# Mixer: how the new convolution-state rows reach DRAM (event order, PSUM bank plan and the life of the U buffer)

A Trainium2 kernel in raw Bass, reviewed for correctness before it was run.

## The reference

~~~python
import math
import jax, jax.numpy as jnp
from jax import lax
import numpy as np
D_MODEL = 1024
BATCH = 1
SEQ = 256
DEPTH = 1
DEC_BATCH = 8
DEC_SEQ = 1
PAST_LEN = 2048
PAGE_SIZE = 128
D_CONV = D_MODEL
CONV_W = 3
N_RET_HEADS = 4
RET_DK = D_MODEL // N_RET_HEADS
RET_DV = 2 * RET_DK
RET_QK = N_RET_HEADS * RET_DK
RET_VDIM = N_RET_HEADS * RET_DV
RET_CHUNK = 128
ROPE_BASE = 10000.0
N_EXPERTS = 32
TOP_K = 4
D_FF = D_MODEL
SWIGLU_ALPHA = 1.702
SWIGLU_LIMIT = 7.0
EXPERT_BLOCK = 128
NORM_EPS = 1e-5
SPLIT_WIDTHS = (D_CONV, D_CONV, D_CONV, RET_QK, RET_QK, RET_VDIM, RET_VDIM, D_MODEL, D_MODEL)
N_IN_COLS = sum(SPLIT_WIDTHS)
kernel_name = "hybrid_conv_retention_moe_step"
def rmsnorm(x, g):
    x32 = x.astype(jnp.float32)
    y = x32 * lax.rsqrt(jnp.mean(x32 * x32, axis=-1, keepdims=True) + NORM_EPS)
    return (y * g.astype(jnp.float32)).astype(x.dtype)
def rotary(x, pos):
    half = x.shape[-1] // 2
    inv = ROPE_BASE ** (-jnp.linspace(0.0, 1.0, half, dtype=jnp.float32))
    ang = pos.astype(jnp.float32)[:, None] * inv[None, :]
    cos = jnp.cos(ang)[None, :, None, :]
    sin = jnp.sin(ang)[None, :, None, :]
    x32 = x.astype(jnp.float32)
    x1, x2 = x32[..., :half], x32[..., half:]
    return jnp.concatenate([x1 * cos - x2 * sin, x1 * sin + x2 * cos], axis=-1)
def retention_chunkwise(q, k, v, s0):
    B, L, H, DK = q.shape
    DV = v.shape[-1]
    C = math.gcd(L, RET_CHUNK)
    n = L // C
    log_g = jnp.log1p(-jnp.exp2(-5.0 - jnp.arange(H, dtype=jnp.float32)))
    pos = jnp.arange(C, dtype=jnp.float32)
    diff = pos[:, None] - pos[None, :]
    decay_mask = jnp.where(diff >= 0, jnp.exp(jnp.maximum(diff, 0.0)[None] * log_g[:, None, None]), 0.0)
    q_decay = jnp.exp((pos + 1.0)[None, :] * log_g[:, None])[..., None]
    k_decay = jnp.exp((C - 1.0 - pos)[None, :] * log_g[:, None])[..., None]
    chunk_decay = jnp.exp(C * log_g)[:, None, None]
    def to_chunks(t):
        return t.reshape(B, n, C, H, t.shape[-1]).transpose(1, 0, 3, 2, 4)
    qc, kc, vc = to_chunks(q), to_chunks(k), to_chunks(v.astype(jnp.float32))
    def step(S, inp):
        qb, kb, vb = inp
        scores = jnp.einsum('bhqd,bhkd->bhqk', qb, kb) * decay_mask
        intra = jnp.einsum('bhqk,bhkv->bhqv', scores, vb)
        cross = jnp.einsum('bhqd,bhdv->bhqv', qb * q_decay, S)
        S_new = chunk_decay * S + jnp.einsum('bhkd,bhkv->bhdv', kb * k_decay, vb)
        return S_new, intra + cross
    s_final, out = lax.scan(step, s0.astype(jnp.float32), (qc, kc, vc))
    out = out.transpose(1, 0, 3, 2, 4).reshape(B, L, H, DV)
    return out, s_final.astype(s0.dtype)
def short_conv(u, buf, w):
    L = u.shape[1]
    full = jnp.concatenate([buf.astype(u.dtype), u], axis=1)
    y = w[0] * full[:, 0:L]
    for i in range(1, CONV_W):
        y = y + w[i] * full[:, i:i + L]
    return y, full[:, -(CONV_W - 1):]
def mixer(xn, pos, conv_buf, ret_state, w_in, conv_w, w_a, w_b, w_o):
    B, L, _ = xn.shape
    proj = jnp.einsum('bld,dc->blc', xn, w_in)
    idx = [int(i) for i in np.cumsum(SPLIT_WIDTHS)[:-1]]
    cb, cc, ch, q, k, v, g, ga, gb = jnp.split(proj, idx, axis=-1)
    conv_out, conv_new = short_conv(cc * ch, conv_buf, conv_w)
    o_a = jnp.einsum('blc,cd->bld', cb * conv_out, w_a)
    qh = rotary(q.reshape(B, L, N_RET_HEADS, RET_DK), pos)
    kh = rotary(k.reshape(B, L, N_RET_HEADS, RET_DK), pos) * (RET_DK ** -0.5)
    vh = v.reshape(B, L, N_RET_HEADS, RET_DV)
    r, ret_new = retention_chunkwise(qh, kh, vh, ret_state)
    r = r * lax.rsqrt(jnp.mean(r * r, axis=-1, keepdims=True) + NORM_EPS)
    r = (jax.nn.silu(g.astype(jnp.float32)) * r.reshape(B, L, RET_VDIM)).astype(xn.dtype)
    o_b = jnp.einsum('blv,vd->bld', r, w_b)
    merged = jax.nn.sigmoid(ga) * o_a + jax.nn.sigmoid(gb) * o_b
    return jnp.einsum('bld,de->ble', merged, w_o), conv_new, ret_new
def expert_ffn(xb, w1, b1, w2, b2):
    h = xb @ w1 + b1
    gate, up = h[:, :D_FF], h[:, D_FF:]
    gate = jnp.minimum(gate, SWIGLU_LIMIT)
    up = jnp.clip(up, -SWIGLU_LIMIT, SWIGLU_LIMIT)
    glu = gate * jax.nn.sigmoid(SWIGLU_ALPHA * gate)
    return ((up + 1.0) * glu) @ w2 + b2
def moe_ffn(x, w_router, b_router, w_e1, b_e1, w_e2, b_e2):
    shp = x.shape
    xt = x.reshape(-1, D_MODEL)
    T = xt.shape[0]
    logits = xt.astype(jnp.float32) @ w_router.astype(jnp.float32) + b_router.astype(jnp.float32)
    top_vals, top_idx = lax.top_k(logits, TOP_K)
    gates = jax.nn.softmax(top_vals, axis=-1)
    TK = T * TOP_K
    flat_e = top_idx.reshape(TK)
    order = jnp.argsort(flat_e, stable=True)
    sorted_e = flat_e[order]
    counts = jnp.zeros((N_EXPERTS,), jnp.int32).at[flat_e].add(1)
    padded = (counts + EXPERT_BLOCK - 1) // EXPERT_BLOCK * EXPERT_BLOCK
    pad_end = jnp.cumsum(padded)
    pad_start = pad_end - padded
    start = jnp.cumsum(counts) - counts
    dest = pad_start[sorted_e] + jnp.arange(TK, dtype=jnp.int32) - start[sorted_e]
    n_blocks = -(-TK // EXPERT_BLOCK) + N_EXPERTS
    rows = n_blocks * EXPERT_BLOCK
    token_of = (order // TOP_K).astype(jnp.int32)
    row_token = jnp.zeros((rows,), jnp.int32).at[dest].set(token_of)
    block_expert = jnp.minimum(
        jnp.searchsorted(pad_end, jnp.arange(n_blocks, dtype=jnp.int32) * EXPERT_BLOCK, side='right'),
        N_EXPERTS - 1).astype(jnp.int32)
    xb = xt[row_token].reshape(n_blocks, EXPERT_BLOCK, D_MODEL)
    def run_block(args):
        blk, e = args
        return expert_ffn(blk, w_e1[e], b_e1[e], w_e2[e], b_e2[e])
    yb = lax.map(run_block, (xb, block_expert)).reshape(rows, D_MODEL)
    y_assign = yb[dest] * gates.reshape(TK)[order][:, None].astype(x.dtype)
    y = jnp.zeros((T, D_MODEL), x.dtype).at[token_of].add(y_assign.astype(x.dtype))
    return y.reshape(shp)
def layer(x, pos, conv_buf, ret_state, norm1, w_in, conv_w, w_a, w_b, w_o,
          norm2, w_router, b_router, w_e1, b_e1, w_e2, b_e2):
    m, conv_new, ret_new = mixer(rmsnorm(x, norm1), pos, conv_buf, ret_state, w_in, conv_w, w_a, w_b, w_o)
    h = x + m
    h = h + moe_ffn(rmsnorm(h, norm2), w_router, b_router, w_e1, b_e1, w_e2, b_e2)
    return h, conv_new, ret_new
def setup_inputs(seed: int = 0) -> dict:
    key = jax.random.key(seed)
    ks = jax.random.split(key, 20)
    f32 = jnp.float32
    nrm = lambda k, s, sc: jax.random.normal(k, s, f32) * sc
    return {
        "x_prompt": nrm(ks[0], (BATCH, SEQ, D_MODEL), 1.0),
        "x_sample": nrm(ks[1], (DEC_BATCH, DEC_SEQ, D_MODEL), 1.0),
        "state_conv": nrm(ks[2], (DEPTH, DEC_BATCH, CONV_W - 1, D_CONV), 0.5),
        "state_ret": nrm(ks[3], (DEPTH, DEC_BATCH, N_RET_HEADS, RET_DK, RET_DV), 0.1),
        "norm1": 1.0 + nrm(ks[4], (DEPTH, D_MODEL), 0.02),
        "w_in": nrm(ks[5], (DEPTH, D_MODEL, N_IN_COLS), D_MODEL ** -0.5),
        "conv_w": nrm(ks[6], (DEPTH, CONV_W, D_CONV), CONV_W ** -0.5),
        "w_a": nrm(ks[7], (DEPTH, D_CONV, D_MODEL), D_CONV ** -0.5),
        "w_b": nrm(ks[8], (DEPTH, RET_VDIM, D_MODEL), RET_VDIM ** -0.5),
        "w_o": nrm(ks[9], (DEPTH, D_MODEL, D_MODEL), D_MODEL ** -0.5),
        "norm2": 1.0 + nrm(ks[10], (DEPTH, D_MODEL), 0.02),
        "w_router": nrm(ks[11], (DEPTH, D_MODEL, N_EXPERTS), D_MODEL ** -0.5),
        "b_router": nrm(ks[12], (DEPTH, N_EXPERTS), 0.01),
        "w_e1": nrm(ks[13], (DEPTH, N_EXPERTS, D_MODEL, 2 * D_FF), D_MODEL ** -0.5),
        "b_e1": nrm(ks[14], (DEPTH, N_EXPERTS, 2 * D_FF), 0.02),
        "w_e2": nrm(ks[15], (DEPTH, N_EXPERTS, D_FF, D_MODEL), D_FF ** -0.5),
        "b_e2": nrm(ks[16], (DEPTH, N_EXPERTS, D_MODEL), 0.02),
        "norm_f": 1.0 + nrm(ks[17], (D_MODEL,), 0.02),
    }
def reference(x_prompt, x_sample, state_conv, state_ret, norm1, w_in, conv_w, w_a, w_b, w_o,
              norm2, w_router, b_router, w_e1, b_e1, w_e2, b_e2, norm_f):
    B, L = x_prompt.shape[0], x_prompt.shape[1]
    pos_p = jnp.arange(L, dtype=jnp.int32)
    pos_s = PAST_LEN + jnp.arange(x_sample.shape[1], dtype=jnp.int32)
    h_p, h_s = x_prompt, x_sample
    conv_p_l, ret_p_l, conv_s_l, ret_s_l = [], [], [], []
    for l in range(DEPTH):
        conv0 = jnp.zeros((B, CONV_W - 1, D_CONV), x_prompt.dtype)
        ret0 = jnp.zeros((B, N_RET_HEADS, RET_DK, RET_DV), state_ret.dtype)
        h_p, cp, rp = layer(h_p, pos_p, conv0, ret0, norm1[l], w_in[l], conv_w[l], w_a[l], w_b[l], w_o[l],
                            norm2[l], w_router[l], b_router[l], w_e1[l], b_e1[l], w_e2[l], b_e2[l])
        h_s, cs, rs = layer(h_s, pos_s, state_conv[l], state_ret[l], norm1[l], w_in[l], conv_w[l], w_a[l],
                            w_b[l], w_o[l], norm2[l], w_router[l], b_router[l], w_e1[l], b_e1[l], w_e2[l], b_e2[l])
        conv_p_l.append(cp); ret_p_l.append(rp); conv_s_l.append(cs); ret_s_l.append(rs)
    y_prompt = rmsnorm(h_p, norm_f)
    y_sample = rmsnorm(h_s, norm_f)
    conv_prompt = jnp.stack(conv_p_l)
    ret_prompt = jnp.stack(ret_p_l)
    conv_sample = jnp.stack(conv_s_l)
    ret_sample = jnp.stack(ret_s_l)
    return (y_prompt, y_sample, conv_prompt, ret_prompt, conv_sample, ret_sample)
_drawn_inputs = setup_inputs
def setup_inputs(seed=0):
    import zlib
    import numpy as np
    out = dict(_drawn_inputs(seed))
    spreads = {}
    factors = {'b_router': 2.813, 'b_e1': 5.501, 'b_e2': 6.277, 'norm_f': 2.87}
    for name, (base, spread) in spreads.items():
        noise = np.random.default_rng([zlib.crc32(name.encode()), seed]).standard_normal(out[name].shape)
        drawn = base * np.exp(spread * noise) if base else spread * noise
        out[name] = __import__('jax').numpy.asarray(drawn.astype(out[name].dtype))
    for name, factor in factors.items():
        out[name] = (out[name] * factor).astype(out[name].dtype)
    return out
~~~

## The kernel before

This version passed the check below.

Parts that the change does not touch are left out, as marked.

~~~python
import concourse.bass as bass
from concourse import mybir
from contextlib import ExitStack
import numpy as np
F32 = mybir.dt.float32
BF16 = mybir.dt.bfloat16
I32 = mybir.dt.int32
ALU = mybir.AluOpType
ACT = mybir.ActivationFunctionType
AX = mybir.AxisListType
D = 1024
LP = 256
NS = 8
T = LP + NS
TT = 3
ROWS = (128, 128, NS)
KD = D // 128
H = 4
DK = D // H
DV = 2 * DK
NV = DV // 128
PAST = 2048
E = 32
TOP = 4
SLOTS = 64
PAIRS = E // 2
MAX_ROUNDS = -(-T // SLOTS)
ALPHA = 1.702
LIMIT = 7.0
EPS = 1e-5
PRIMED = 1
ADDS = 5
ADD_BANKS = (3, 6, 7, 4, 2)
TURN_BANKS = (5, 3)
Y_BANKS = (4, 2)
ADD_TILES = ((0, 0), (0, 1), (1, 0), (1, 1))
TILE_ORDER = (2, 0, 1)
SPLITS = ((0, 2, 0, D), (0, 0, 0, D), (1, 2, 0, D), (1, 0, 0, D),
          (0, 1, 0, D // 2), (0, 1, D // 2, D), (1, 1, 0, D // 2), (1, 1, D // 2, D))
RANKED = 4096.0
RING = 12
CH = 2048
MIXER_CHUNKS = 5 * RING
# ... lines 44 to 46 left out
PAIR_CHUNKS = 2 * (W1_CHUNKS + W2_CHUNKS)
WIDE = W1_KS * 2 * D
SLOT_CHUNKS = WIDE // CH
RING_SLOTS = RING // SLOT_CHUNKS
WIDE_SLOTS = RING_SLOTS + 2
USES = 2 * PAIR_CHUNKS // WIDE_SLOTS
FIRST_ORDER = (0, 1, 2, 3, 6, 4, 5, 7, 8, 9, 10, 11)
COUNTED = PAIR_CHUNKS - 4
C_ID = 0
C_TRI = C_ID + 128
C_KDEC = C_TRI + 128
C_SLOT = C_KDEC + 2 * H
C_THR = C_SLOT + SLOTS
C_PICK = C_THR + MAX_ROUNDS
C_COS = C_PICK + E + 2
C_SIN, C_COSK, C_SINK = C_COS + T, C_COS + 2 * T, C_COS + 3 * T
C_MASK = C_COS + 4 * T
N_CONST = C_MASK + H * LP
TABLE_PARTS = (0, C_COS, C_MASK, N_CONST)
W_CB, W_CC, W_CH, W_Q, W_K, W_V, W_G, W_GA, W_GB = (0, 1024, 2048, 3072, 4096, 5120, 7168, 9216, 10240)
# ... lines 67 to 130 left out
def laid_out_experts(inputs):
# ... lines 132 to 136 left out
    return out
def along_partitions(rows):
    return np.ascontiguousarray(rows.T.reshape(KD, 128, len(rows)).transpose(1, 0, 2))
def laid_out_rows(inputs):
    return along_partitions(np.concatenate((inputs["state_conv"][0].reshape(2 * NS, D), inputs["conv_w"][0],
# ... lines 142 to 146 left out
PROJ_BANKS = 3
RS_BANK, TURN_BANK, SUM_BANK = 3, 4, 5
DEFERRED = (2, 3)
STEP_EVERY = 6.2
VALUES_TO_STEP = 18.0
CONV_ORDER = (("cc", 0), ("ch", 0), ("cc", 1), ("cb", 0), ("ch", 1))
def mixer_order():
    main = []
    def proj(name, work=3.6):
        main.extend([(("proj", name, j), work) for j in range(4)])
    for h in range(H):
        if h % 2 == 0:
            proj(("q", h // 2))
            proj(("k", h // 2))
        main.extend([(("v", h, 2), 2.2), (("vs", h), 0.0), (("v", h, 0), 7.0), (("qs", h), 0.0), (("kt", h), 0.5),
                     (("sc", h), 1.4), (("v", h, 1), 7.0)])
        proj(("g", h))
        main.append((("out", h), 2.7))
        main.append((("save", h), 0.0) if h in DEFERRED else (("st", h), 3.6))
    turned = []
    for n, g in CONV_ORDER + (("ga", 0), ("cb", 1)):
        proj((n, g))
        if turned:
            main.insert(len(main) - 2, turned.pop())
        if n == "ch":
            main.append((("taps", g), 0.0))
            turned.append((("ct", g), 0.5))
    order, due, held, summed, ends = [], [], [], [], []
    now, last, n = 0.0, 0.0, 0
    values_at = {}
    for event, work in main:
        order.append(event)
        now += work
        if event[0] == "vs":
            values_at[event[1]] = now
        if work < 2.0:
            continue
        if ends:
            order.append(ends.pop(0))
        if summed:
            order.append(("step", summed[0]))
            if summed[0] % NS == NS - 1:
                ends += [(what, summed[0] // NS) for what in ("rsT", "sqr", "ss")]
            summed.pop()
        if held:
            summed.append(held.pop())
        if due:
            order.append(("dot", due[0]))
            held.append(due.pop())
        if n < H * NS and n // NS in values_at and now - values_at[n // NS] > VALUES_TO_STEP \
                and now - last >= STEP_EVERY:
            order.append(("prep", n))
            due.append(n)
            n += 1
            last = now
            now += 0.6
    assert n == H * NS and not due and not held and not summed and not ends
    order += [("proj", ("ga", 1), j) for j in range(4)]
    for name in ("wa", "gb", "wb"):
        for g in range(2):
            order += [("proj", (name, g), j) for j in range(4)]
    at = {e: i for i, e in enumerate(order)}
    assert len(at) == len(order)
    assert at["ss", H - 2] < at["proj", ("ga", 0), 0]
    for h in range(H - 2):
        assert at["ss", h] < at["proj", ("g", h + 2), 0] and at["rsT", h] < at["qs", h + 2]
    return order
def bank_plan(order):
    count, plan = [0] * 8, {}
    def use(name, bank):
        count[bank] += 1
        plan[name] = (bank, count[bank])
    use("x_sums", SUM_BANK)
    n = 0
    for event in order:
        what, *which = event
        if what in ("proj", "v"):
            use(event, n % PROJ_BANKS)
            n += 1
        elif what == "step" and which[0] % NS == 0:
            use(("rs", which[0] // NS), RS_BANK)
        elif what in ("rsT", "kt"):
            use(event, TURN_BANK)
        elif what in ("sc", "ss"):
            use(event, SUM_BANK)
        elif what in ("out", "st"):
            use((what, which[0], 0), 6)
            use((what, which[0], 1), 7)
        elif what == "ct":
            use(event, TURN_BANK)
    use(("wo", 2, 0), 4)
    for t in range(2):
        for c in range(2):
            use(("wo", t, c), 2 * t + c)
    use(("hT", 2, 0), 0)
    for n, (t, g) in enumerate([(0, 0), (0, 1), (1, 0), (1, 1)]):
        use(("hT", t, g), 5 + n % 3)
    use("logits", 1)
    use("last_logits", 6)
    use("rank", 2)
    use("count", 1)
    for i, h in enumerate(DEFERRED):
        use(("st", h, 0), (0, 3)[i])
        use(("st", h, 1), (4, 2)[i])
    return plan, count
def build(nc, a, o):
    order = mixer_order()
    plan, uses = bank_plan(order)
    ctx = ExitStack()
    with ctx:
        def sb(name, shape, dt=F32):
            return ctx.enter_context(nc.sbuf_tensor(name, shape, dt))
        def sem(name):
            return ctx.enter_context(nc.semaphore(name))
# ... lines 261 to 273 left out
        def view(at, *dims):
# ... lines 275 to 277 left out
            if len(dims) == 2:
                v = v.rearrange("p (a b) -> p a b", a=dims[0])
            if len(dims) == 3:
                v = v.rearrange("p (a b c) -> p a b c", a=dims[0], b=dims[1])
            return v
# ... lines 283 to 293 left out
        v_sb = view(11872, 2, DV)
        values = [v_sb, v_sb, v_sb, view(14000, 2, DV)]
        vs_sb = view(12896, 128)
        ktok = view(13024, 2, DK)
        sc = view(13536, 384)
        st = view(14000, 2, DV)
        sq = view(15100, NV, T)
        rinv = view(16160, T)
        rq = view(16424, 2, DV)
        one_col = view(21576, 63)
        qv = view(21640, 2, 2 * NS)
        ks = view(17448, 2, 2 * NS)
        S = [view(17480 + 1024 * n, 2, DV) for n in range(3)]
        vb = [view(20552 + 512 * n, DV) for n in range(2)]
        cc = view(8704, 4, T)
        U = view(9760, 4, T + 2)
        cv = view(10824, 4, T)
        aT = view(11880, KD, T)
        ctok = view(14000, D)
        merged = view(6592, KD, T)
        gas = merged
        gbs = view(8704, KD, T)
        xn2 = [view(0, D), cst[:, C_COS:C_COS + D], view(1024, D)]
        hT = view(8704, KD, T)
        ws = view(0, D)
        route = view(19168, 20, E)
        squares2 = [view(10816, D), view(10816 + 3 * D // 2, D), view(18144, D)]
        xp = view(10816, 3 * 2 * D // 2).bitcast(BF16).rearrange("p (t n d) -> p t n d", n=3, t=2)
        v_kept = [view(15072, 2, DV), view(16096, 2, DV)]
        k_kept = [view(17120, 2, DK), view(17632, 2, DK)]
        st_kept = [cst[:, C_COS + at:C_COS + at + D].rearrange("p (k v) -> p k v", k=2) for at in (D, 0)]
        xps = view(13888, D // 2).bitcast(BF16)
        P = view(2048, TT * 2 * SLOTS // 2).bitcast(BF16).rearrange("p (t s) -> p t s", s=SLOTS)
        Pg = view(14400, TT * 2, SLOTS)
        pick = view(2240, SLOTS).bitcast(BF16).rearrange("p (e s) -> p e s", e=2)
        xgT = view(0, KD, 128)
        gcl = view(1024, 2, 512)
# ... lines 331 to 336 left out
        ysb = view(18144, D)
        pgT = view(21344, LP + 32)
        n2b = cst[:, C_COS + D:C_COS + 2 * D]
        b2 = view(17148, D)
# ... lines 341 to 355 left out
        psum = [ctx.enter_context(nc.psum_tensor(f"bank{n}", [128, 512], F32)) for n in range(8)]
# ... lines 357 to 363 left out
        v_kept_dram = nc.dram_tensor("v_kept", (len(DEFERRED), 128, 2, DV), F32, kind="Internal").ap()
        k_kept_dram = nc.dram_tensor("k_kept", (len(DEFERRED), 128, 2, DK), F32, kind="Internal").ap()
        v_dram = nc.dram_tensor("v_decode", (H, NS, DV), F32, kind="Internal").ap()
# ... lines 367 to 416 left out
        block = ctx.enter_context(nc.Block())
        def fill(pe, name):
            bank, n = plan[name]
            if n > 1:
                pe.wait_ge(emptied[bank], n - 1)
            return psum[bank]
        def fills(ins, name):
            ins.then_inc(filled[plan[name][0]], 1)
        def read(eng, name):
            bank, n = plan[name]
            eng.wait_ge(filled[bank], n)
            return psum[bank]
        def empties(ins, name):
            ins.then_inc(emptied[plan[name][0]], 1)
        def was_read(eng, name):
            bank, n = plan[name]
            eng.wait_ge(emptied[bank], n)
        def was_filled(eng, name):
            bank, n = plan[name]
            eng.wait_ge(filled[bank], n)
# ... lines 437 to 440 left out
        def _(sp):
# ... lines 442 to 450 left out
            def load_first(j, n):
                c = slice(512 * j, 512 * (j + 1))
                sp.dma_start(ring[:, n, c], w_mixer[n][:, c]).then_inc(first_w[j][n] if j < 3 else chunk[n], 16)
            sp.dma_start(par[:, :, :], a["rows"]).then_inc(par_in, 16)
            load_raw(0)
            load_first(0, 0)
# ... lines 457 to 535 left out
            sp.dma_start(nfb, a["norm_f"].rearrange("(o n) -> o n", o=1).to_broadcast([128, D])).then_inc(tail_in, 16)
            sp.wait_ge(kept_read, 2 * len(DEFERRED))
            for i, h in enumerate(DEFERRED):
                sp.dma_start(o["ret_prompt"][0, 0, h].rearrange("(k p) v -> p k v", p=128), st_kept[i]).then_inc(kept_out, 16)
# ... lines 540 to 546 left out
            sp.wait_ge(y_out, 16 * 7)
            sp.wait_ge(kept_out, 16 * len(DEFERRED))
        @block.gpsimd
        def _(pool):
# ... lines 551 to 576 left out
            pool.dma_start(router_b[:, :], a["b_router"].to_broadcast([128, E])).then_inc(router_in, 16)
            pool.dma_start(o["conv_sample"][0, :, 0, :], a["state_conv"][0, :, 1, :]).then_inc(row0_out, 16)
            for n in range(3):
                load(n)
# ... lines 581 to 591 left out
            for n in range(3):
                pool.wait_ge(S_out[n], 16 * len(range(n, total, 3)))
            pool.wait_ge(rT_ready, H)
            was_filled(pool, ("ss", H - 1))
            pool.memset(pgT[:, T:LP + 32], 0.0).then_inc(pad_zero, 1)
            pool.dma_start(b1[0:E, :], a["b_e1"][0]).then_inc(late_in, 16)
            pool.dma_start(b2[0:E, :], a["b_e2"][0]).then_inc(late_in, 16)
            pool.dma_start(n2b[:, :], a["norm2"][0:1, :].to_broadcast([128, D])).then_inc(late_in, 16)
            pool.wait_ge(prepared, 1)
            pool.wait_ge(saved, 32 * len(DEFERRED))
            for i in range(len(DEFERRED)):
                pool.dma_start(v_kept[i], v_kept_dram[i]).then_inc(kept_in, 16)
# ... lines 604 to 646 left out
        def _(ac):
# ... lines 648 to 657 left out
            for event in order:
                what, *which = event
                if what == "prep":
                    n = which[0]
                    ac.wait_ge(S_in[n % 3], 16 * (n // 3 + 1))
                    ac.activation(S[n % 3], S[n % 3], ACT.Copy, scale=gamma(n // NS)).then_inc(S_scaled, 1)
                    continue
                if what == "dot":
# ... lines 666 to 668 left out
                    if n >= 2:
# ... lines 670 to 672 left out
                        else:
                            ac.wait_ge(rq_used, (NS - 1) * was_h + was_b + 1)
                    ac.activation(rq[:, n % 2, :], S[n % 3][:, 0, :], ACT.Copy, scale=qv[:, h % 2, b:b + 1]).then_inc(rq_half, 1)
                    continue
                h = which[0]
                if what == "v":
                    t = which[1]
                    bank = read(ac, event)
                    if t < 2:
                        if t == 0 and h >= 1:
                            if h == H - 1:
                                ac.wait_ge(st_out, 16 * (H - len(DEFERRED)))
                            else:
                                was_filled(ac, ("st", h - 1, 1))
# ... lines 687 to 695 left out
                elif what == "kt":
                    bank = read(ac, event)
                    if h == H - 1:
                        ac.wait_ge(saved, 32)
                    for t in range(2):
                        ins = ac.activation(ktok[:, t, :], bank[:, DK * t:DK * (t + 1)], ACT.Copy,
                                            scale=cst[:, C_KDEC + 2 * h + t:C_KDEC + 2 * h + t + 1])
                    empties(ins, event)
                elif what == "out":
                    for g in range(2):
                        use = ("out", h, g)
                        bank = read(ac, use)
                        empties(ac.activation(rT[:, NV * h + 2 * g:NV * h + 2 * g + 2, 0:LP],
                                              bank[:, :].rearrange("p (a q) -> p a q", a=2), ACT.Copy), use)
                elif what == "save":
                    for t in range(2):
                        was_read(ac, ("v", h, t))
                    was_read(ac, ("kt", h))
                    i = DEFERRED.index(h)
                    ac.dma_start(v_kept_dram[i], values[h]).then_inc(saved, 16)
                    ac.dma_start(k_kept_dram[i], ktok[:, :, :]).then_inc(saved, 16)
                elif what == "st":
                    for g in range(2):
                        use = ("st", h, g)
                        bank = read(ac, use)
                        if g == 0 and h >= 1:
                            ac.wait_ge(st_out, 16 * h)
                        empties(ac.activation(st[:, g, :], bank[:, :], ACT.Copy), use)
                    for g in range(2):
                        was_read(ac, ("st", h, g))
                    ac.dma_start(o["ret_prompt"][0, 0, h].rearrange("(k p) v -> p k v", p=128), st[:, :, :]).then_inc(st_out, 16)
                elif what == "sqr":
                    was_read(ac, ("rsT", h))
                    for g in range(2):
                        was_read(ac, ("out", h, g))
                    if h >= 1:
                        was_filled(ac, ("ss", h - 1))
                    ac.activation(sq[:, :, :], rT[:, NV * h:NV * (h + 1), :], ACT.Square).then_inc(sq_ready, 1)
                elif what == "ss":
                    bank = read(ac, event)
                    if h >= 1:
                        ac.wait_ge(rT_ready, h)
                    empties(ac.activation(rinv[:, :], bank[:, 0:T], ACT.Sqrt, scale=1.0 / DV, bias=stat[:, 15:16]), event)
                elif what == "ct":
                    bank = read(ac, event)
                    if h == 0:
                        was_filled(ac, ("out", H - 1, 1))
                        ac.wait_ge(saved, 32 * len(DEFERRED))
                    empties(ac.activation(ctok[0:NS + 2, 512 * h:512 * (h + 1)], bank[0:NS + 2, :], ACT.Copy), event)
                    if h == 1:
                        for g in range(2):
                            was_read(ac, ("ct", g))
                        ac.dma_start(o["conv_prompt"][0, 0], ctok[0:2, :]).then_inc(ctok_out, 16)
                        ac.dma_start(o["conv_sample"][0, :, 1, :], ctok[2:2 + NS, :]).then_inc(ctok_out, 16)
                elif what == "proj":
                    (name, g), j = which
                    if name == "g":
                        bank = read(ac, event)
                        if j == 0 and g >= 2:
                            ac.wait_ge(rT_ready, g - 1)
                        ac.activation(sg[:, g % 2, j, :], bank[:, 0:T], ACT.Sigmoid).then_inc(gate_sig, 1)
                    elif name == "cc":
                        bank = read(ac, event)
                        if g == 1:
                            was_read(ac, ("proj", ("ch", 0), j))
                        empties(ac.activation(cc[:, j, :], bank[:, 0:T], ACT.Copy), event)
                    elif name in ("ga", "gb"):
                        bank = read(ac, event)
                        if name == "ga" and j == 0:
                            ac.wait_ge(rT_ready, H - 1 + g)
                        if (name, g, j) == ("gb", 0, 0):
                            was_filled(ac, ("proj", ("wa", 1), 3))
                        dst = (gas if name == "ga" else gbs)[:, 4 * g + j, :]
                        empties(ac.activation(dst, bank[:, 0:T], ACT.Sigmoid), event)
            def norm2(t):
                n = ROWS[t]
                ac.activation(squares2[t][0:n, :], hx[0:n, t, :], ACT.Square, accum_out=stat[0:n, t:t + 1]).then_inc(sumsq2, 1)
                ac.wait_ge(mean2, TILE_ORDER.index(t) + 1)
                ac.activation(stat[:, 6 + t:7 + t], stat[:, 3 + t:4 + t], ACT.Sqrt).then_inc(root2, 1)
            def split(part, t, lo=0, hi=D):
                n = ROWS[t]
                if part == 0:
                    ac.wait_ge(xn2_ready, TILE_ORDER.index(t) + 1 + (1 if lo else 0))
                else:
                    ac.wait_ge(rest_ready, SPLITS.index((0, t, lo, hi)) + 1)
                dst = xp[:, t, part, lo:hi] if t < 2 else sample_part[0:n, part, :]
                ac.activation(dst, xn2[t][0:n, lo:hi], ACT.Copy).then_inc(part_ready, 1)
            use = ("wo", 2, 0)
            bank = read(ac, use)
            for j in range(4):
                ins = ac.activation(ws[0:NS, 256 * j:256 * (j + 1)], bank[32 * j:32 * j + NS, 0:256], ACT.Copy)
            empties(ins, use)
            ac.wait_ge(h_decode, 1)
            norm2(2)
# ... lines 790 to 794 left out
            split(0, 0)
            bank = read(ac, ("hT", 0, 1))
            empties(ac.activation(hT[:, 4:8, 0:128], bank[:, :].rearrange("p (k q) -> p k q", k=4), ACT.Copy), ("hT", 0, 1))
            split(1, 2)
            split(1, 0)
            ac.wait_ge(rest_ready, SPLITS.index((1, 2, 0, D)) + 1)
            ac.wait_ge(part_ready, SPLITS.index((1, 2, 0, D)) + 1)
            for part in range(3):
                ac.activation(xps[32 * part:32 * part + NS, :], sample_part[0:NS, part, :], ACT.Copy).then_inc(xps_ready, 1)
            ac.wait_ge(hs_zero, 1)
            for j in range(4):
                ac.activation(hs[32 * j:32 * j + NS, :], hx[0:NS, 2, 256 * j:256 * (j + 1)], ACT.Copy).then_inc(hs_ready, 1)
            for c in range(2):
                was_read(ac, ("wo", 1, c))
# ... lines 809 to 812 left out
            def low_half(g):
                ac.wait_ge(gathered, 2 * g + (1 + PRIMED))
                ac.activation(xgT[:, 0:4, :], psum[6][:, :].rearrange("p (k s) -> p k s", k=4), ACT.Copy).then_inc(xg_lo, 1)
            def state_half(i, g):
                ac.activation(st_kept[i][:, g, :], read(ac, ("st", DEFERRED[i], g))[:, :], ACT.Copy).then_inc(kept_read, 1)
            ac.wait_ge(xn2_ready, 4)
            state_half(0, 0)
# ... lines 820 to 824 left out
            split(1, 1, D // 2, D)
            ac.wait_ge(rest_ready, len(SPLITS))
            state_half(1, 0)
            state_half(1, 1)
            ac.wait_ge(rounds_ready, 1)
            rounds = ac.value_load(rounds_i[0:1, 0:1], min_val=1, max_val=MAX_ROUNDS)
            with ac.Fori(0, rounds) as r:
                with ac.Fori(0, PAIRS) as pair:
                    it = r * PAIRS + pair
                    ac.wait_ge(pg_turned, it + (1 + PRIMED))
                    ac.wait_ge(pad_zero, 1)
                    ac.activation(pgT[:, 0:T], psum[TURN_BANKS[0]][:, 0:T], ACT.Copy).then_inc(pgT_ready, 1)
                    for e in range(2):
                        ac.wait_ge(g_clip, 2 * it + e + 1)
# ... lines 839 to 841 left out
                        ac.wait_ge(act_turned, 2 * it + e + 1)
                        ac.activation(actT[:, e, :], psum[TURN_BANKS[e]][:, :], ACT.Copy).then_inc(actT_ready, 1)
                    for e in range(2):
                        ac.wait_ge(down_done, 2 * it + e + 1)
# ... lines 846 to 866 left out
            ac.wait_ge(gained, 1)
            ac.activation(y_gained, y_gained, ACT.Copy, scale=stat[:, 11:12]).then_inc(y_last, 1)
            ac.wait_ge(y_last, 1)
            ac.dma_start(o["y_prompt"][0, 128:256, 512:D], y_gained).then_inc(y_out, 16)
            ac.wait_ge(row0_out, 16)
            ac.wait_ge(st_out, 16 * (H - len(DEFERRED)))
        @block.vector
        def _(v):
            steps = [0]
            for primed in (P_ready, xg_hi):
                v.sem_inc(primed, PRIMED)
            v.sem_inc(added, ADDS)
            def own(ins):
                steps[0] += 1
                ins.then_inc(dve, 1)
            def settle():
                v.wait_ge(dve, steps[0])
            def prepare_experts():
                v.wait_ge(router_in, 32)
                v.tensor_tensor(router[:, :, :], router[:, :, :], par[:, :, R_NORM2:R_NORM2 + 1].to_broadcast([128, KD, E]),
                                ALU.mult).then_inc(router_ready, 1)
                v.wait_ge(late_in, 48)
                was_filled(v, ("proj", ("wa", 1), 3))
                v.wait_ge(ctok_out, 32)
                for bias, parts, n in ((b1, bp, 2 * D), (b2, bp2, D)):
                    own(v.memset(parts[3 * E:128, :], 0.0))
                    src = bias[0:E, :]
                    for part in range(3):
                        own(v.tensor_copy(bias_part[0:E, 0:n], src))
                        settle()
                        if part < 2:
                            own(v.tensor_tensor(bias_rest[0:E, 0:n], src, bias_part[0:E, 0:n], ALU.subtract))
                        own(v.tensor_copy(parts[E * part:E * (part + 1), :], bias_part[0:E, 0:n]))
                        settle()
                        src = bias_rest[0:E, 0:n]
                v.sem_inc(prepared, 1)
            def mean_to(src, dst, out_sem):
                v.tensor_scalar(dst, src, 1.0 / D, EPS, ALU.mult, ALU.add).then_inc(out_sem, 1)
            v.wait_ge(const_set, 7)
            own(v.memset(stat[:, 15:16], EPS))
            v.wait_ge(par_in, 16)
            for k in range(KD):
# ... lines 909 to 924 left out
            def normalize():
# ... lines 926 to 928 left out
                v.wait_ge(xn_ready, 1)
                v.tensor_copy(xsT[:, :, 0:NS], xnT[:, :, LP:T]).then_inc(xsT_ready, 1)
            def rotate(event):
                _, (name, g), j = event
# ... lines 933 to 949 left out
            for event in order:
# ... lines 951 to 1010 left out
                elif what == "taps":
                    g = which[0]
                    v.wait_ge(saved, 32 * len(DEFERRED))
                    def tap(j, i):
                        return par[:, 4 * g + j, R_CONV + i:R_CONV + i + 1]
# ... lines 1016 to 1023 left out
                    for j in range(4):
                        own(v.scalar_tensor_tensor(cv[:, j, 0:LP], U[:, j, 1:LP + 1], tap(j, 1), cv[:, j, 0:LP], ALU.mult, ALU.add))
                        own(v.scalar_tensor_tensor(cv[:, j, LP:T], old[:, j, 1, :], tap(j, 1), cv[:, j, LP:T], ALU.mult, ALU.add))
                    settle()
                    for j in range(4):
                        own(v.scalar_tensor_tensor(cv[:, j, :], U[:, j, 2:T + 2], tap(j, 2), cv[:, j, :], ALU.mult, ALU.add))
                    settle()
                elif what == "proj":
                    (name, g), j = which
                    if name in ("q", "k"):
                        if (name, g, j) == ("q", 1, 0):
                            was_filled(v, ("sc", 1))
                            was_filled(v, ("kt", 1))
                        if j % 2 == 1:
                            rotate(event)
                        if (name, g, j) == ("q", 0, 1):
                            normalize()
                        if (name, g, j) == ("q", 0, 3):
                            v.wait_ge(cst_in[0], 16)
                            own(v.tensor_copy(tri_b[:, :], tri))
                    elif name == "g":
                        v.wait_ge(gate_sig, 4 * g + j + 1)
                        bank = psum[plan[event][0]]
                        empties(v.tensor_tensor(sg[:, g % 2, j, :], sg[:, g % 2, j, :], bank[:, 0:T], ALU.mult), event)
                        if j == 3:
                            for i in range(4):
                                was_read(v, ("proj", (name, g), i))
                    elif name == "ch":
                        bank = read(v, event)
                        was_read(v, ("proj", ("cc", g), j))
                        if (g, j) == (0, 0):
                            was_filled(v, ("out", H - 1, 1))
                            own(v.memset(U[:, :, 0:2], 0.0))
                        if (g, j) == (1, 0):
                            was_filled(v, ("ct", 0))
                        empties(v.tensor_tensor(U[:, j, 2:T + 2], bank[:, 0:T], cc[:, j, :], ALU.mult), event)
                    elif name == "cb":
                        bank = read(v, event)
                        empties(v.tensor_tensor(aT[:, 4 * g + j, :], bank[:, 0:T], cv[:, j, :], ALU.mult), event)
                    elif name == "wa":
                        bank = read(v, event)
                        was_read(v, ("proj", ("ga", g), j))
                        empties(v.tensor_tensor(merged[:, 4 * g + j, :], gas[:, 4 * g + j, :], bank[:, 0:T], ALU.mult), event)
                        if (g, j) == (1, 3):
                            prepare_experts()
                    elif name == "wb":
                        bank = read(v, event)
                        was_read(v, ("proj", ("gb", g), j))
                        empties(v.tensor_tensor(gbs[:, 4 * g + j, :], gbs[:, 4 * g + j, :], bank[:, 0:T], ALU.mult), event)
                        was_read(v, event)
                        was_read(v, ("proj", ("wa", g), j))
                        v.tensor_tensor(merged[:, 4 * g + j, :], merged[:, 4 * g + j, :], gbs[:, 4 * g + j, :], ALU.add)\
                            .then_inc(merged_ready, 1)
            def turned(t, g):
                n = ROWS[t]
                use = ("hT", t, g)
                k = 4 if t < 2 else KD
                empties(v.tensor_copy(hT[:, 4 * g:4 * g + k, 128 * t:128 * t + n],
                                      read(v, use)[:, 0:k * n].rearrange("p (k q) -> p k q", k=k)), use)
            L, ex, gt, eq, ceq = (route[:, 3 * i:3 * i + 3, :] for i in range(5))
            top8 = route[:, 18, 0:8 * TT].rearrange("p (t i) -> p t i", t=TT)
# ... lines 1085 to 1267 left out
        def _(pe):
# ... lines 1269 to 1310 left out
            for event in order:
# ... lines 1312 to 1373 left out
                elif what == "st":
                    h = which[0]
                    was_read(pe, ("kt", h))
                    for g in range(2):
                        bank = fill(pe, ("st", h, g))
                        for t in range(2):
                            ins = pe.matmul(bank[:, :], ktok[:, t, 128 * g:128 * (g + 1)], values[h][:, t, :], start=t == 0, stop=t == 1)
                        fills(ins, ("st", h, g))
                elif what == "step":
                    n = which[0]
                    h, b = divmod(n, NS)
                    use = ("rs", h)
                    bank = fill(pe, use) if b == 0 else psum[RS_BANK]
                    pe.wait_ge(const_set, 7)
                    pe.wait_ge(rq_ready, n + 1)
                    for j in range(NV):
                        ins = pe.matmul(bank[32 * j:32 * (j + 1), 0:128], one_col[:, 31 - b:63 - b],
                                        rq[:, n % 2, 128 * j:128 * (j + 1)], start=b == 0, stop=b == NS - 1)
                    if b < NS - 1:
                        ins.then_inc(rq_used, 1)
                    else:
                        fills(ins, use)
                elif what == "rsT":
                    h = which[0]
                    bank = fill(pe, event)
                    was_read(pe, ("rs", h))
                    fills(pe.transpose(bank[:, 0:128], rs_t[:, :], ident), event)
                elif what == "ss":
                    h = which[0]
                    bank = fill(pe, event)
                    pe.wait_ge(sq_sum, h + 1)
                    fills(pe.matmul(bank[:, 0:T], ones[:, :], sq[:, 0, :], start=True, stop=True), event)
                elif what == "ct":
                    g = which[0]
                    bank = fill(pe, event)
                    for j in range(4):
                        was_read(pe, ("proj", ("ch", g), j))
                    for j in range(4):
                        ins = pe.transpose(bank[0:NS + 2, 128 * j:128 * (j + 1)], U[:, j, LP:T + 2], ident)
                    fills(ins, event)
            n = chunks_of("wo", 2)
            for i in range(4):
                chunk_ready(n + i)
            assert at[0] == MIXER_CHUNKS
            def out_product(t, c, ks=range(KD)):
                bank = fill(pe, ("wo", t, c)) if ks[0] == 0 else psum[plan["wo", t, c][0]]
                for k in ks:
                    ins = pe.matmul(bank[:, :], merged[:, k, 128 * t:128 * (t + 1)], weight(n + 2 * c + k // 4, k % 4),
                                    start=k == 0, stop=k == KD - 1)
                if ks[-1] == KD - 1:
                    fills(ins, ("wo", t, c))
            def turn(t, g):
                rows = ROWS[t]
                if t == 2:
                    pe.wait_ge(h_decode, 1)
                else:
                    was_read(pe, ("wo", t, g))
                bank = fill(pe, ("hT", t, g))
                for i in range(4 if t < 2 else KD):
                    k = 4 * g + i
                    ins = pe.transpose(bank[:, rows * i:rows * (i + 1)], hx[0:rows, t, 128 * k:128 * (k + 1)],
                                       ident[0:rows, 0:rows])
                fills(ins, ("hT", t, g))
            def route_logits(t, ks=range(KD)):
                if t == 1 and ks[0] == 0:
                    fill(pe, "last_logits")
                rows = ROWS[t]
                for g in range(2 if t < 2 else 1):
                    if 4 * g in ks:
                        was_read(pe, ("hT", t, g))
                for k in ks:
                    ins = pe.matmul(psum[plan[bank_of_logits(t)][0]][0:rows, E * t:E * (t + 1)], hT[:, k, 128 * t:128 * t + rows],
                                    router[:, k, :], start=k == 0, stop=k == KD - 1)
                return ins
            def final_states(first, last):
                pe.wait_ge(kept_in, 32 * len(DEFERRED))
                for step in range(first, last):
                    i, g, t = step // 4, step // 2 % 2, step % 2
# ... lines 1452 to 1531 left out
            def combine(n):
# ... lines 1533 to 1538 left out
                for i, (t, c) in enumerate(ADD_TILES):
                    pe.matmul(psum[ADD_BANKS[i + 1]][:, :], pgT[:, 128 * t:128 * (t + 1)], ysb[:, 512 * c:512 * (c + 1)],
                              start=True, stop=True).then_inc(combined, 1)
            def expert_pair(r, pair, two, half, first=False, alone=False, last=False):
                it = r * PAIRS + pair
# ... lines 1544 to 1585 left out
                if first:
                    pe.wait_ge(kept_read, 2 * len(DEFERRED))
                    pe.wait_ge(rest_ready, len(SPLITS))
                pe.wait_ge(added, ADDS * it + ADDS)
                def turn_acts(e):
# ... lines 1591 to 1635 left out
            pe.wait_ge(tail_in, 32)
            pe.matmul(psum[3][:, 0:1], same_row, stat[:, 4:5], start=True, stop=True).then_inc(hs_summed, 1)
INPUTS = ["x_prompt", "x_sample", "state_conv", "state_ret", "norm2",
          "w_router", "b_router", "b_e1", "b_e2", "norm_f"]
OUTPUTS = [("y_prompt", (1, LP, D)), ("y_sample", (NS, 1, D)), ("conv_prompt", (1, 1, 2, D)),
           ("ret_prompt", (1, 1, H, DK, DV)), ("conv_sample", (1, NS, 2, D)), ("ret_sample", (1, NS, H, DK, DV))]
def kernel(**inputs):
# ... lines 1643 to 1652 left out
    a = {n: nc.dram_tensor(f"in_{n}", x.shape, F32, kind="ExternalInput").ap() for n, x in arrays.items()}
    o = {n: nc.dram_tensor(f"out_{n}", s, F32, kind="ExternalOutput").ap() for n, s in OUTPUTS}
# ... lines 1655 to 1658 left out
~~~

## The change

The last convolution inputs of the prompt and of the decode rows were transposed on the tensor engine, copied to the token-major buffer `ctok` and stored from there. This version stores them straight from the channel-major buffer `U`, with one strided DMA per 128-channel block for the prompt rows and one for the decode rows. The PE transposes, their two uses of the turn bank, the ACT copies and `ctok` all go away. The waits that guarded `U` and `ctok` become waits on the completion count of the sixteen stores.

~~~diff
--- before.py
+++ after.py
@@ -162,16 +162,13 @@
                      (("sc", h), 1.4), (("v", h, 1), 7.0)])
         proj(("g", h))
         main.append((("out", h), 2.7))
         main.append((("save", h), 0.0) if h in DEFERRED else (("st", h), 3.6))
-    turned = []
     for n, g in CONV_ORDER + (("ga", 0), ("cb", 1)):
         proj((n, g))
-        if turned:
-            main.insert(len(main) - 2, turned.pop())
         if n == "ch":
             main.append((("taps", g), 0.0))
-            turned.append((("ct", g), 0.5))
+            main.append((("rows", g), 0.0))
     order, due, held, summed, ends = [], [], [], [], []
     now, last, n = 0.0, 0.0, 0
     values_at = {}
     for event, work in main:
@@ -231,10 +228,8 @@
             use(event, SUM_BANK)
         elif what in ("out", "st"):
             use((what, which[0], 0), 6)
             use((what, which[0], 1), 7)
-        elif what == "ct":
-            use(event, TURN_BANK)
     use(("wo", 2, 0), 4)
     for t in range(2):
         for c in range(2):
             use(("wo", t, c), 2 * t + c)
@@ -308,9 +303,8 @@
         cc = view(8704, 4, T)
         U = view(9760, 4, T + 2)
         cv = view(10824, 4, T)
         aT = view(11880, KD, T)
-        ctok = view(14000, D)
         merged = view(6592, KD, T)
         gas = merged
         gbs = view(8704, KD, T)
         xn2 = [view(0, D), cst[:, C_COS:C_COS + D], view(1024, D)]
@@ -735,19 +729,15 @@
                     bank = read(ac, event)
                     if h >= 1:
                         ac.wait_ge(rT_ready, h)
                     empties(ac.activation(rinv[:, :], bank[:, 0:T], ACT.Sqrt, scale=1.0 / DV, bias=stat[:, 15:16]), event)
-                elif what == "ct":
-                    bank = read(ac, event)
-                    if h == 0:
-                        was_filled(ac, ("out", H - 1, 1))
-                        ac.wait_ge(saved, 32 * len(DEFERRED))
-                    empties(ac.activation(ctok[0:NS + 2, 512 * h:512 * (h + 1)], bank[0:NS + 2, :], ACT.Copy), event)
-                    if h == 1:
-                        for g in range(2):
-                            was_read(ac, ("ct", g))
-                        ac.dma_start(o["conv_prompt"][0, 0], ctok[0:2, :]).then_inc(ctok_out, 16)
-                        ac.dma_start(o["conv_sample"][0, :, 1, :], ctok[2:2 + NS, :]).then_inc(ctok_out, 16)
+                elif what == "rows":
+                    for j in range(4):
+                        was_read(ac, ("proj", ("ch", h), j))
+                    for j in range(4):
+                        c = slice(512 * h + 128 * j, 512 * h + 128 * (j + 1))
+                        ac.dma_start(o["conv_prompt"][0, 0][:, c].rearrange("r p -> p r"), U[:, j, LP:LP + 2], allow_slow_non_contiguous=True).then_inc(ctok_out, 16)
+                        ac.dma_start(o["conv_sample"][0, :, 1, c].rearrange("r p -> p r"), U[:, j, LP + 2:T + 2], allow_slow_non_contiguous=True).then_inc(ctok_out, 16)
                 elif what == "proj":
                     (name, g), j = which
                     if name == "g":
                         bank = read(ac, event)
@@ -762,8 +752,10 @@
                     elif name in ("ga", "gb"):
                         bank = read(ac, event)
                         if name == "ga" and j == 0:
                             ac.wait_ge(rT_ready, H - 1 + g)
+                        if (name, g, j) == ("gb", 1, 0):
+                            ac.wait_ge(ctok_out, 16 * 16)
                         if (name, g, j) == ("gb", 0, 0):
                             was_filled(ac, ("proj", ("wa", 1), 3))
                         dst = (gas if name == "ga" else gbs)[:, 4 * g + j, :]
                         empties(ac.activation(dst, bank[:, 0:T], ACT.Sigmoid), event)
@@ -886,9 +878,9 @@
                 v.tensor_tensor(router[:, :, :], router[:, :, :], par[:, :, R_NORM2:R_NORM2 + 1].to_broadcast([128, KD, E]),
                                 ALU.mult).then_inc(router_ready, 1)
                 v.wait_ge(late_in, 48)
                 was_filled(v, ("proj", ("wa", 1), 3))
-                v.wait_ge(ctok_out, 32)
+                v.wait_ge(ctok_out, 16 * 16)
                 for bias, parts, n in ((b1, bp, 2 * D), (b2, bp2, D)):
                     own(v.memset(parts[3 * E:128, :], 0.0))
                     src = bias[0:E, :]
                     for part in range(3):
@@ -1054,9 +1046,9 @@
                         if (g, j) == (0, 0):
                             was_filled(v, ("out", H - 1, 1))
                             own(v.memset(U[:, :, 0:2], 0.0))
                         if (g, j) == (1, 0):
-                            was_filled(v, ("ct", 0))
+                            v.wait_ge(ctok_out, 16 * 8)
                         empties(v.tensor_tensor(U[:, j, 2:T + 2], bank[:, 0:T], cc[:, j, :], ALU.mult), event)
                     elif name == "cb":
                         bank = read(v, event)
                         empties(v.tensor_tensor(aT[:, 4 * g + j, :], bank[:, 0:T], cv[:, j, :], ALU.mult), event)
@@ -1402,16 +1394,8 @@
                     h = which[0]
                     bank = fill(pe, event)
                     pe.wait_ge(sq_sum, h + 1)
                     fills(pe.matmul(bank[:, 0:T], ones[:, :], sq[:, 0, :], start=True, stop=True), event)
-                elif what == "ct":
-                    g = which[0]
-                    bank = fill(pe, event)
-                    for j in range(4):
-                        was_read(pe, ("proj", ("ch", g), j))
-                    for j in range(4):
-                        ins = pe.transpose(bank[0:NS + 2, 128 * j:128 * (j + 1)], U[:, j, LP:T + 2], ident)
-                    fills(ins, event)
             n = chunks_of("wo", 2)
             for i in range(4):
                 chunk_ready(n + i)
             assert at[0] == MIXER_CHUNKS
~~~

## The check

The check is the build for the chip, then a run in the instruction-level simulator with its race detector on. The run must end, and the outputs must be finite and agree with the reference within bounds. The ways it can end:

A. it passes
B. a data race: two accesses to the same memory (SBUF, PSUM or DRAM) that nothing orders, a PSUM bank conflict among them
C. a semaphore race: a wait that different increments can meet, or an increment or clear that is not ordered with a wait and can change what the wait sees
D. deadlock or hang: instructions wait on each other for ever, whether the build finds the cycle, the simulator stops, or the run times out
E. NaN or inf turns up in an output or on the way
F. wrong values: finite, but they differ from the reference by more than the check allows
G. a read of memory that was never written or still holds another tile's data, or an access out of bounds
H. the build refuses the kernel: no space, an operand or instruction that the hardware rules do not allow, or a check of the builder such as low-precision accumulation
I. the chip stops the program with an error

## The review, before the run

**Life of `U` (highest risk).** `U = view(9760, 4, T + 2)` covers words 9760..10824. It is now read by in-flight DMAs instead of by PE. ACT issues those after `was_read(ac, ("proj", ("ch", h), j))` for all four j. That count comes from the vector instruction that writes `U[:, j, 2:T + 2]`, so the stores follow the writes.

Later writers of these words include:
- Vector, group 1: `v.wait_ge(ctok_out, 16 * 8)` stands before the first write at `(1, 0)`, and j = 1..3 follow on the same engine.
- ACT, `gb` group 1: `gbs[:, 4:8]` is 9760..10816, all inside `U`. `ac.wait_ge(ctok_out, 16 * 16)` stands at `("gb", 1, 0)`. `gb` group 0 ends exactly at 9760 and touches only `cc`.
- The last eight words, 10816..10824, are `U[:, 3, 258:266]`, the decode columns of j = 3. `squares2[0]` and `xp` start there. ACT reaches them after its 256 wait, and `prepare_experts` on vector also waits 256.

**Counts.** Each group issues 4 × 2 DMAs of 16, which is 128; two groups give 256. Group 1's stores need `U` written again, and that write needs 128 first. So only group 0's eight stores can meet the 128 wait, and no partial count can release it. The 256 waits need every store, so the outputs have landed before the end.

**Waits that went away.** ACT no longer waits for `saved` at 64 or for `("out", H - 1, 1)` at this place. They protected `ctok`, which shared words with `values[3]` and `st`. Vector still waits `saved` in `taps`. ACT inherits that through group 1's `ch` increments before it writes `xp` or `xps`. PE's `out` matmuls precede the `cc` fills that ACT reads. Vector's lost `was_filled(("ct", 0))` is covered by its read of the later `ch` fill.

**Order and deadlock.** `rows` follows `taps` in the one list that ACT, vector and PE walk. ACT waits there only for vector's earlier `ch` events, which need ACT's earlier `cc` copies. The visible loops have no `else`, so PE and vector skip `rows`.

Dropping 0.5 of work twice could have shifted the decode steps. Working the schedule through, prep 26 still falls after the third `cc` group 1 product (7.8 since the last, above 6.2). Prep 31 falls after the first `ga` group 0 product. Step 31 then comes at the fourth, and `rsT`, `sqr` and `ss` fall in `cb` group 1. All 32 preps drain and the asserts hold.

**Banks.** `bank_plan` recounts bank 4 without `ct`, so `("wo", 2, 0)` waits for the last remaining use. The visible waits take their counts from the plan.

**Values and shapes.** `U` index 2 + t holds u[t]. `LP:LP + 2` is therefore prompt rows 254 and 255, and `LP + 2:T + 2` is the eight decode rows. The channels `512 * h + 128 * j` match the old layout. Both sides are [128, 2] or [128, 8] fp32, and every word read was written. Row 0 of `conv_sample` is stored elsewhere, at disjoint addresses.

**DMA form.** The Trainium skill's DMA page says a non-contiguous last dimension costs one descriptor per element. That is at most 1024 here, or 64 data descriptors per engine with 128 outermost, far below its limit. Stores of neighbouring j interleave in DRAM but share no byte. The old kernel already stored interleaved rows of `conv_sample` from two queues.

**Least trusted place.** The `allow_slow_non_contiguous=True` stores: the builder must accept the keyword and the 4-byte runs, and the race detector must treat the interleaved column blocks exactly. A wait for `ctok_out` at 32 in an omitted line would be too weak, but every visible one was updated.

Chances: A 82%, B 5%, C 2%, D 2%, E 0.5%, F 1.5%, G 1%, H 5.5%, I 0.5%.

Forecast: A

## The result

The version passed the check. It also gave the right result on a Trainium2 chip.

## An earlier try

An earlier version of this change failed with a data race:

~~~text
RaceCondition: Single-core race (core 0)
WRITE(arena) without proper synchronization with prior op READ(arena) that updates ctok_out to 144, but this WRITE only waited on ctok_out >= 128. The prior op is SDMA packets on HWDGE queue of Activation (qActDynamicHW) engines 0,1,2,3,4,5,6,7,8,9,10,11,12,13,14,15 (#30 on engine 0).
Prior Instruction I-1440 : ACT DMACopy wait:S[emptied0]>=22 out=[dt.float32@out_conv_prompt_set+512:[[1, 128], [1024, 2], [1, 1]]] in=[dt.float32@arena_set+10016:[[21700, 128], [1, 2], [1, 1]]] queue=qActDynamicHW mode=Copy oob_is_err=True cce_op=AluOpType.bypass single_packet=False ant_dge_precooked=True  update:S[ctok_out]+=16
Current Instruction I-1489 : ACT Activation wait:S[filled1]>=30 out=[dt.float32@arena_set+9760:[[21700, 128], [1, 264]]] in=[dt.float32@bank1_set:[[512, 128], [1, 264]], 0, 1, 0] func=ActivationFunctionType.Sigmoid  update:S[emptied1]++1
~~~

From that version to this one:

~~~diff
--- before.py
+++ after.py
@@ -747,18 +747,20 @@
                     elif name == "cc":
                         bank = read(ac, event)
                         if g == 1:
                             was_read(ac, ("proj", ("ch", 0), j))
                         empties(ac.activation(cc[:, j, :], bank[:, 0:T], ACT.Copy), event)
                     elif name in ("ga", "gb"):
                         bank = read(ac, event)
                         if name == "ga" and j == 0:
                             ac.wait_ge(rT_ready, H - 1 + g)
+                        if (name, g, j) == ("gb", 1, 0):
+                            ac.wait_ge(ctok_out, 16 * 16)
                         if (name, g, j) == ("gb", 0, 0):
                             was_filled(ac, ("proj", ("wa", 1), 3))
                         dst = (gas if name == "ga" else gbs)[:, 4 * g + j, :]
                         empties(ac.activation(dst, bank[:, 0:T], ACT.Sigmoid), event)
             def norm2(t):
                 n = ROWS[t]
                 ac.activation(squares2[t][0:n, :], hx[0:n, t, :], ACT.Square, accum_out=stat[0:n, t:t + 1]).then_inc(sumsq2, 1)
                 ac.wait_ge(mean2, TILE_ORDER.index(t) + 1)
                 ac.activation(stat[:, 6 + t:7 + t], stat[:, 3 + t:4 + t], ACT.Sqrt).then_inc(root2, 1)
~~~

## Which parts matter

Each of these was run through the same check:

- the change without its part at lines 312 to 749 (from `ctok = view(14000, D)`) of the kernel before: deadlocked ("DeadlockException: Deadlock detected! / simulate(): machine quiescent with 38 timeline(s) still parked — deadlock: /   core 0 I-1417: parked on SemWait { wait: SyncWait { sync_type: semaphore, id: 174, ant_name: Some("S_new"), wait_mode: sem_ge_imm, wait_value: Some(30), wait_reg: None }, receive_overhead_ns: 4 }")
- the change without its part at lines 766 to 766 (from `if (name, g, j) == ("gb", 0, 0):`) of the kernel before: failed with a data race ("RaceCondition: Single-core race (core 0) / WRITE(arena) without proper synchronization with prior op READ(arena) that updates ctok_out to 144, but this WRITE only waited on ctok_out >= 128. The prior op is SDMA packets on HWDGE queue of Activation (qActDynamicHW) engines 0,1,2,3,4,5,6,7,8,9,10,11,12,13,14,15 (#30 on engine 0). / Prior Instruction I-1440 : ACT DMACopy wait:S[emptied0]>=22 out=[dt.float32@out_conv_prompt_set+512:[[1, 128], [1024, 2], [1, 1]]] in=[dt.float32@arena_set+10016:[[21700, 128], [1, 2], [1, 1]]] queue=qActDynamicHW mode=Copy oob_i")
- the change without its part at lines 890 to 890 (from `v.wait_ge(ctok_out, 32)`) of the kernel before: failed with a data race ("RaceCondition: Single-core race (core 0) / WRITE(arena) without proper synchronization with prior op READ(arena) that updates ctok_out to 256, but this WRITE only waited on ctok_out >= 128. The prior op is SDMA packets on HWDGE queue of Activation (qActDynamicHW) engines 0,1,2,3,4,5,6,7,8,9,10,11,12,13,14,15 (#37 on engine 0). / Prior Instruction I-1447 : ACT DMACopy out=[dt.float32@out_conv_sample_set+1920:[[1, 128], [2048, 8], [1, 1]]] in=[dt.float32@arena_set+10816:[[21700, 128], [1, 8], [1, 1]]] queue=qActDynamicHW mode=Copy oob_is_err=True cce_op=Al")

## Why

The stores read `U` while ACT and vector move on, so the safety of later writes to those words rests on `ctok_out`. Each group issues four blocks of two stores, 8 × 16 = 128, and both groups make 256.

**Writes before stores.** ACT issues the stores after `was_read(ac, ("proj", ("ch", h), j))` for all four j. That counts vector's `U[:, j, 2:T + 2]` writes.

**Group 1 overwriting group 0.** Vector stops at `v.wait_ge(ctok_out, 16 * 8)` before the write at `(1, 0)`. Group 1's stores need that write first, so only group 0's eight stores can bring the count to 128. A smaller number would let vector write under a store in flight (not run).

**`gb` group 1 on ACT.** `gbs[:, 4, :]` starts at 8704 + 4 × 264 = 9760, the first word of `U`. What orders it is `ac.wait_ge(ctok_out, 16 * 16)` at `("gb", 1, 0)`.

The earlier try and the second part left out show that this line is needed. ACT's Sigmoid wrote words 9760 to 10023 with nothing to order it after the read of a group 1 prompt store from 10016, which is `U[:, 0, 256:258]`. That store takes the count to 144, and only 128 had been waited for.

Issuing the DMA on ACT gives ACT no knowledge that it has finished. Vector's 256 wait in `prepare_experts` does not reach ACT in time either. The `gb` group 0 guard, `was_filled(ac, ("proj", ("wa", 1), 3))`, is a PE fill, made before vector handles that product. Banks rotate by three, so the fill for `("gb", 1, 0)` waits for the release of `("gb", 0, 1)`, which ACT itself makes. The releases by vector in that chain all precede `prepare_experts`.

The wait is not needed at `("gb", 0, 0)`: `gb` group 0 covers 8704 to 9759, the words of `cc`, and stops where `U` begins.

**Vector's own 256.** `v.wait_ge(ctok_out, 16 * 16)` in `prepare_experts` is also needed. Left at 32, it is met already, because vector passed 128 earlier. That run raced with the last decode store of group 1: source 10816 is `U[:, 3, 258:266]`, and its increment is the one to 256.

The writing instruction is cut off in the message. Its guard of only 128, and the place of the changed wait, point to vector's writes in `prepare_experts`. The layouts of `bp`, `bp2`, `bias_part` and `bias_rest` are left out above, so this stays an inference.

**No wait is left without its increments.** In code order vector first waits for 128 at `ch` `(1, 0)`; the increments come only from ACT's earlier `rows` event. With the ACT part left out, the order holds `rows` but ACT knows only `ct`, so no store is issued. Vector then waits for ever for stores that ACT never starts. The tool names another parked wait, `S_new` at 30; how that follows from vector's stop is in lines left out, so the link is inferred. In the full change ACT's `rows` depends only on earlier `ch` events, and its 256 wait only on stores it has already queued.

**Values and form.** `LP:LP + 2` holds prompt rows 254 and 255; `LP + 2:T + 2` holds the eight decode rows. The traces show the expected patterns: `[[1, 128], [1024, 2], [1, 1]]` at offset 512, and `[[1, 128], [2048, 8], [1, 1]]` at 1920 = 1024 + 896. The builder accepted the 4-byte runs, and the outputs agreed.

**Not settled.** The waits that went away on ACT (`saved`, `("out", H - 1, 1)`) and on PE were not tested one by one. The passing run shows only that the check found no fault without them as the code stands.

## On a chip

The simulator pass alone would leave open how the chip handles many 4-byte stores to neighbouring addresses, which the Trainium skill's DMA page says fall below the 512 bytes under which the DMA engines read, modify and write. The reported Trainium2 run gave the right result, so this version is settled there as far as that run goes. Whether the change is faster is not shown.

## The review in hindsight

The review was right. The deciding step was to work out the words of `U` (9760..10824) and check the later writers it named against a wait. "`gbs[:, 4:8]` is 9760..10816, all inside `U`. `ac.wait_ge(ctok_out, 16 * 16)` stands at `("gb", 1, 0)`" is exactly the place where the earlier try raced. The remark that `gb` group 0 touches only `cc` explains why the wait belongs at group 1.

It also followed the last eight words, 10816..10824, and these are the source of the store that raced when vector's wait stayed at 32. Its warning that a wait "at 32" would be too weak matches that run.

One step was thinner than it looked. For those eight words it named only the later users `squares2[0]` and `xp`, reached by ACT, and added that "`prepare_experts` on vector also waits 256" without saying what that wait protects. The run shows that it protects something of its own: the racing writer had waited only for 128, so it was not ordered behind ACT's 256. The layouts that would name that writer are left out above, so the gap could not be closed by reading.

The 5.5% on H was a fair doubt; the build took both the keyword and the patterns.

## What to carry to other kernels

When a store moves from a staging buffer to the working buffer itself, list every later writer of those words by address range, on every engine, and check that each is ordered behind the completion of every store that reads them. A wait on one engine protects another only if the second is ordered behind it, and issuing a DMA does not tell the issuing engine that it has landed. When the number of stores on a semaphore changes, recompute every wait on it: here the old 32 raced, and changing the waits without the stores that raise them deadlocked.
